# A change to a kernel

A Trainium2 kernel in Tile. Each change is traced through the code before it is run; then its result is given, and at the end why.

## The inputs

From the reference program:

~~~python
D_MODEL = 1024
BATCH = 1
SEQ = 1024
DEPTH = 1
DEC_BATCH = 1
DEC_SEQ = 512
PAST_LEN = 128
M_HEADS = 4
M_HEAD_DIM = 256
M_WIDTH = M_HEADS * M_HEAD_DIM
M_CHUNK = 128
M_CONV = 3
A_PATTERNS = ((128, 1), (512, 4), (2048, 16))
N_GROUPS = 3
A_HEADS = 8
A_HEAD_DIM = 64
A_WIDTH = A_HEADS * A_HEAD_DIM
A_QBLOCK = 64
N_BUCKETS = 32
MAX_DISTANCE = 1024
EPS = 1e-6
N_BRANCHES = 2
IN_SPLITS = (2 * M_WIDTH, M_WIDTH, M_WIDTH, M_WIDTH, 2 * M_HEADS, 2 * M_HEADS,
             3 * N_GROUPS * A_WIDTH, A_WIDTH, N_BRANCHES * D_MODEL)
IN_COLS = sum(IN_SPLITS)
kernel_name = "hybrid_mlstm_dilated_attn_encoder"
_drawn_inputs = setup_inputs
def setup_inputs(seed: int = 0) -> dict:
    key = jax.random.key(seed)
    ks = jax.random.split(key, 14)
    f32 = jnp.float32
    nrm = lambda k_, shape: jax.random.normal(k_, shape, f32)
    return {
        "x_prompt": nrm(ks[0], (BATCH, SEQ, D_MODEL)),
        "x_sample": nrm(ks[1], (DEC_BATCH, DEC_SEQ, D_MODEL)),
        "pre_norm_w": 1.0 + 0.1 * nrm(ks[2], (DEPTH, D_MODEL)),
        "w_in": nrm(ks[3], (DEPTH, D_MODEL, IN_COLS)) * D_MODEL ** -0.5,
        "m_conv_w": nrm(ks[4], (DEPTH, M_CONV, 2 * M_WIDTH)) * M_CONV ** -0.5,
        "m_conv_b": 0.01 * nrm(ks[5], (DEPTH, 2 * M_WIDTH)),
        "m_igate_b": 0.1 * nrm(ks[6], (DEPTH, 2, M_HEADS)),
        "m_fgate_b": jnp.linspace(3.0, 6.0, M_HEADS, dtype=f32)[None, None, :] + 0.1 * nrm(ks[7], (DEPTH, 2, M_HEADS)),
        "m_head_norm_w": 1.0 + 0.1 * nrm(ks[8], (DEPTH, M_HEADS, M_HEAD_DIM)),
        "w_proj_m": nrm(ks[9], (DEPTH, M_WIDTH, D_MODEL)) * M_WIDTH ** -0.5,
        "w_proj_a": nrm(ks[10], (DEPTH, A_WIDTH, D_MODEL)) * A_WIDTH ** -0.5,
        "w_out": nrm(ks[11], (DEPTH, D_MODEL, D_MODEL)) * D_MODEL ** -0.5,
        "post_norm_w": 1.0 + 0.1 * nrm(ks[12], (DEPTH, D_MODEL)),
        "rel_bias_table": 0.5 * nrm(ks[13], (N_BUCKETS, N_GROUPS, A_HEADS)),
    }
def setup_inputs(seed=0):
    import zlib
    import numpy as np
    out = dict(_drawn_inputs(seed))
    spreads = {}
    factors = {'m_conv_b': 8.0, 'm_igate_b': 42.989}
    for name, (base, spread) in spreads.items():
        noise = np.random.default_rng([zlib.crc32(name.encode()), seed]).standard_normal(out[name].shape)
        drawn = base * np.exp(spread * noise) if base else spread * noise
        out[name] = __import__('jax').numpy.asarray(drawn.astype(out[name].dtype))
    for name, factor in factors.items():
        out[name] = (out[name] * factor).astype(out[name].dtype)
    return out
~~~

## The kernel

This version passes the check below. Parts that the changes do not touch are left out, as marked.

~~~python
import itertools
import math
from contextlib import ExitStack
import numpy as np
import concourse.bass as bass
import concourse.tile as tile
from concourse import mybir
from concourse.masks import make_identity
import concourse._compat as _compat
def _quiet(msg, *args, **kwargs):
    kwargs.pop("level", None)
_compat.warn_once_per_call_stack = _quiet
# ... lines 13 to 19 left out
PSUM = bass.MemoryType.PSUM
P = 128
D = 1024
KT = D // P
BLK = 512
# ... lines 25 to 34 left out
VW = 322
# ... lines 36 to 55 left out
        self.S, self.x, self.y, self.n, self.nblk, self.name = S, x, y, S // P, S // BLK, name
        t = lambda shape, what, dt=F32: dram.tile(shape, dt, name=f"{what}_{name}")
        self.qk = t([16, P, S], "qk")
# ... lines 59 to 70 left out
        self.bufs = [{F32R: b, F32: b.bitcast(F32)} for b in bufs]
# ... lines 72 to 128 left out
class Net:
# ... lines 130 to 137 left out
    def pool(self, stack, name, bufs, side, space=None):
        kw = {} if space is None else {"space": space}
        return stack.enter_context(self.tc.tile_pool(name=name, bufs=bufs, side=side, reuse_waits="tile", **kw))
    def mm3(self, out, lhs, rhs, start, stop):
        nc = self.nc
        (lh, ll), (rh, rl) = lhs, rhs
        nc.tensor.matmul(out, lh, rh, start=start, stop=False)
        nc.tensor.matmul(out, lh, rl, start=False, stop=False)
        nc.tensor.matmul(out, ll, rh, start=False, stop=stop)
# ... lines 147 to 163 left out
    def spread(self, rounds):
        self.pace = -(-len(self.queued) // rounds)
    def need(self, group):
        while any(g == group for g, _ in self.queued):
            self.fetch(*self.queued.pop(0)[1])
# ... lines 169 to 171 left out
    def take(self, name, dt=F32R, cols=2048):
        width = 2064 if name[0] == "V" else 2048
        return self.arena.tile([P, width], F32R, name=name, bufs=1)[:, :cols].bitcast(dt)
    def load_w(self, src, kt=KT, cols=P):
        raw = self.wraw.pop(0)
# ... lines 177 to 179 left out
    def split_w(self, raw, n):
        nc = self.nc
        self.flush(lambda p: p[1] == ("w", id(raw)))
        hi, lo = self.wsplit.pop(0)
# ... lines 184 to 203 left out
    def small(self, pool):
# ... lines 205 to 243 left out
    def parts(self, hl, k, x, on=None):
        hi, lo = hl[0][:, k], hl[1][:, k]
        end = self.nc.scalar.activation(hi, x[:, k], AF.Copy)
        low = (on or self.nc.vector).tensor_sub(lo, x[:, k], hi.bitcast(F32))
        if on is not None:
            self.aside = low
        return end
# ... lines 251 to 282 left out
    def short_values(self, T, H, load, vw, sb, ps, r, first, places):
        nc = self.nc
        N = 4 * VW
        fetch = lambda b: [nc.sync.dma_start(raws[b % 2][:, kh], self.a["w_vp"][b // 2, b % 2, kh]) for kh in range(2)]
        raws = first
        for b in range(8):
            raw = raws[b % 2]
            banks = [ps.tile([P, BLK], F32, name="d") for _ in range(4)]
            split = []
            for kh in range(2):
                hi, lo = places.pop(0) if places else (vw.tile([P, N], F32R, name=x, bufs=2) for x in ("vhi", "vlo"))
                with self.tc.high_priority():
                    parts = 4 if b == 0 else 1
# ... lines 296 to 341 left out
    def value_group(self, g, T, H, sb, us, co, ps, late=None, more=None, turn=None):
        nc = self.nc
        store = nc.sync.dma_start
        N = 4 * VW
# ... lines 346 to 350 left out
        def split(x, at=None, parts=1):
            hi, lo = at or place()
# ... lines 353 to 367 left out
        def out(t, blk, jc, c):
            r = slice(blk * BLK + t * P, blk * BLK + (t + 1) * P)
            c0 = 2 * VW * g + VW * jc
            lo, hi = c0, c0 + VW
# ... lines 372 to 434 left out
    def pair_split(self, x, hl):
        n = x.shape[1]
        hi, lo = hl[:, 0], hl[:, 1]
# ... lines 438 to 459 left out
    def unit_pair(self, weights, H, sb, cp, ps):
        nc = self.nc
        wa, wb, (a11, a12), (s1, s2), s, places, (u2, u3) = weights
        split = self.pair_split
# ... lines 464 to 469 left out
        s3, a22 = split(wb, places[0])
# ... lines 471 to 473 left out
        nc.scalar.activation(u2, m1, AF.Copy)
# ... lines 475 to 478 left out
        m7 = product(T3, s3)
# ... lines 480 to 485 left out
        s4, = split(s[:, 1:2], places[1])
# ... lines 487 to 489 left out
    def conv_unit(self, u, T, raw, w):
        nc, S = self.nc, T.S
        cw = self.cw[:, u]
        nc.gpsimd.memset(raw[:, 0:1], 0.0)
        nc.gpsimd.memset(raw[:, S + 1:S + 2], 0.0)
        y, th = w(), w()
        nc.scalar.activation(y, raw[:, 0:S], AF.Identity, scale=cw[:, 0:1], bias=cw[:, 3:4])
        for i in (1, 2):
            nc.vector.scalar_tensor_tensor(y, raw[:, i:i + S], cw[:, i:i + 1], y, op0=OP.mult, op1=OP.add)
# ... lines 499 to 501 left out
        self.put(("qk", T.S, u), T.qk[u], y, y)
# ... lines 503 to 512 left out
    def gated(self, T, i, g):
        nc = self.nc
        nc.scalar.activation(g, g, AF.Copy, scale=self.hnw[:, i:i + 1])
        self.put(("G", T.S, i), T.G[i], g, g, nc.scalar)
    def att_unit(self, j, c, T, w):
        nc, S = self.nc, T.S
        keys, g = j >= 12, j % 12 // 4
        dil = min(DILS[g], S // P)
        hi, lo = w(F32R), w(F32R)
        if g == 0 and not keys:
            parts = [(hi[:, :S - 64], lo[:, :S - 64], c[:, 64:]), (hi[:, S - 64:], lo[:, S - 64:], c[:, :64])]
        else:
            by = lambda z: z.rearrange("p (r i) -> p r i", r=dil)
            parts = [(by(hi), by(lo), c.rearrange("p (i r) -> p r i", r=dil))]
        for h, l, x in parts:
            nc.scalar.activation(h, x, AF.Copy, scale=1.0 if keys else 0.125)
            nc.vector.scalar_tensor_tensor(l, x, 1.0 if keys else 0.125, h.bitcast(F32), op0=OP.mult, op1=OP.subtract)
        self.put(("aqk", T.S, j), T.aqk[0, j], hi.bitcast(F32), hi)
        self.put(("aqk", T.S, j), T.aqk[1, j], lo.bitcast(F32), lo)
    def hold_input(self):
        self.hT = [[self.take(f"H{2 * q + i}").rearrange("p (k t) -> p k t", k=4) for i in range(2)] for q in range(2)]
    def short_input(self, xt):
        for q in range(2):
            for k in range(4):
                end = self.parts(self.hT[q], k, xt[q], None if q else self.nc.gpsimd)
# ... lines 538 to 543 left out
    def unit(self, u, use):
        def make(weights):
            w = weights()
            ps = self.dense()
            for k in range(KT):
                c = slice(k * P, (k + 1) * P)
                h = self.hT[k // 4]
                self.mm3(ps, (w[0][:, c], w[1][:, c]), (h[0][:, k % 4], h[1][:, k % 4]), k == 0, k == KT - 1)
                if k == KT - 1:
                    use(ps)
                yield
        return Unit([(self.a["w_in"][u],)], make)
    def short_units(self, T):
        nc = self.nc
        w = lambda dt=F32: self.sw(dt)
        kept = {}
        def conv(u):
            def use(p):
                self.sg()
                nc.scalar.activation(self.sraw[:, 1:1 + BLK], p, AF.Copy)
                self.conv_unit(u, T, self.sraw, w)
            return self.unit(u, use)
        def z_unit(i):
            def use(p):
                kept[i] = self.silu(p, None, w)
            return self.unit(U_MZ + i, use)
        def o_unit(i):
            def use(p):
                self.gated(T, i, self.silu(p, kept.pop(i), w))
# ... lines 573 to 586 left out
        pair = lambda u: [att(u), att(12 + u)]
        gates = [gate(br, ct) for ct in range(8) for br in (1, 0)]
        units = [x for u in range(4) for x in pair(u)] + [az(i) for i in range(4)] + gates[:12]
# ... lines 590 to 593 left out
        return units + [x for u in range(4, 12) for x in pair(u)] + gates[12:]
# ... lines 595 to 605 left out
    def lanes(self, T, sb, bank):
# ... lines 607 to 611 left out
        p = bank()
# ... lines 613 to 633 left out
        end = slice(P - 1, P)
# ... lines 635 to 637 left out
        p = bank()
# ... lines 639 to 658 left out
        p = bank()
# ... lines 660 to 669 left out
        for d in range(2):
            s = slice(32 * d, 32 * d + 32)
# ... lines 672 to 676 left out
            r = slice(32 * d, 32 * d + 4 * n)
            for j, x in enumerate((mn, wn)):
                self.put(("rw", T.S), T.rw[4 * d:4 * d + 4, :, j].rearrange("h c p -> (h c) p"), x[r], x)
        yield
        p = bank()
        nc.tensor.transpose(p[:, 0:P], q1, self.ident)
        nc.tensor.transpose(p[:, P:P + L], fl, self.ident[:L, :L])
        nc.vector.tensor_copy(T.col.rearrange("p q r -> p (q r)"), p[:, 0:192])
        yield
    def ml_load(self, T, h):
        nc, S, n, b = self.nc, T.S, T.n, h % 2
        if S == BLK:
            qk = self.take(f"Q{b}", F32).rearrange("p (x c s) -> p x c s", x=2, c=2)
            q, k = qk[:, 0], qk[:, 1]
        else:
            q, k = (self.take(f"{x}{b}", F32).rearrange("p (c s) -> p c s", c=2) for x in "QK")
        for z, u in ((q, U_MQ), (k, U_MK)):
            for c in range(2):
                self.queue(("qk", h), ("qk", S, u + 2 * h + c), z[:, c], T.qk[u + 2 * h + c])
        v = []
        both = [self.take(f"V{b}a", cols=2064)] if S == BLK else [self.take(f"V{b}{x}", cols=2064) for x in "ab"]
        for i, x in enumerate([both[0][:, :1032], both[0][:, 1032:]] if S == BLK else both):
            x = x.rearrange("p (n c) -> p n c", c=258)
            with self.tc.issue_after(self.aside.ins):
                if i:
                    nc.gpsimd.memset(x[:, :, 256:258].bitcast(F32), 0.0)
                else:
                    for c in range(2):
                        nc.gpsimd.memset(x[:, :, 256 + c:257 + c].bitcast(F32), 1.0 - 2 * c)
            for c in range(0, n, 4):
                self.queue(("v", h), ("vs", S, h), x[:, c:c + 4, :256].bitcast(F32),
                           T.vs[i, c * P:(c + 4) * P, 256 * h:256 * h + 256].rearrange("(n p) c -> p n c", p=P))
            v.append(x)
        return {"q": q, "k": k, "v": v, "C": [None, None]}
    def mlstm(self, T, fill, steps, first, banks, lead, after, beside=()):
        nc = self.nc
        S, n = T.S, T.n
        rounds = [(h, i, d) for h in range(4) for i in range(n) for d in range(2)]
        head, made, turns, rws = {0: first}, {}, {}, {}
        beside = iter(beside)
        self.lag = 2 if n > 4 else 3
        with ExitStack() as stack:
            sb = self.pool(stack, "ml" + T.name, 2, "right")
            ps = self.ml_ps = self.pool(stack, "ml_ps" + T.name, 2, "right", PSUM)
            bank = {"a": lambda: ps.tile([P, 4, P], F32, name="a"), "num": lambda: ps.tile([P, 512], F32, name="num"),
                    "kv": lambda: ps.tile([P, 2, 512], F32, name="kv", bufs=1)}
            spare = {b: bank[b]() for b in banks}
            psum = lambda b: spare.pop(b, None) if b in spare else bank[b]()
# ... lines 725 to 734 left out
            x0 = self.take("X0", F32)
            hacc = x0[:, :n * 256].rearrange("p (n c) -> p n c", c=256)
            G = (x0[:, 2 * S:4 * S] if S == BLK else self.take("X1", F32)).rearrange("p (c s) -> p c s", c=2)
            fill.stage(steps, lead + len(rounds) + n // 4 + 4)
            def prepare(h):
                self.need(("qk", h))
                x = head[h]
                qT, kT = x["q"], x["k"]
                for c0 in range(0, n, 4):
                    p = psum("a")
# ... lines 745 to 752 left out
                    else:
                        nc.scalar.activation(s0, p, AF.Copy)
# ... lines 755 to 758 left out
                    for c in (c0, c0 + 2):
                        cs = slice(c * P, (c + 2) * P)
                        p = psum("a")
# ... lines 762 to 764 left out
                        self.copied = nc.scalar.activation(kT[:, :, cs], p.rearrange("p (a x) d -> p a (x d)", a=2), AF.Copy)
# ... lines 766 to 773 left out
            def front(k):
                h, i, d = rounds[k]
                x = head[h]
                c = i if d == 0 else n - 1 - i
                cs = slice(c * P, (c + 1) * P)
# ... lines 779 to 781 left out
                rm = sb.tile([P, P], F32, name="rm")
                with self.tc.issue_after(self.copied.ins) if k < 2 else ExitStack():
                    nc.scalar.activation(rm, rw[:, 0], AF.Exp, scale=-1.0, bias=uc)
                s = st[0][h % 2][:, c] if d == 0 else st[1][h % 2][c // 4][:, c % 4]
                nc.vector.scalar_tensor_tensor(rm, rm, 1.0, s, op0=OP.min, op1=OP.mult)
                sch = sb.tile([P, P], F32R, name="sch")
                scl = sb.tile([P, P], F32R, name="scl")
                nc.scalar.activation(sch, rm, AF.Copy)
                nc.gpsimd.tensor_sub(scl, rm, sch.bitcast(F32))
                m = made[k] = {"rw": rw, "sc": (sch, scl), "fl": flc}
                if i > 0:
# ... lines 793 to 796 left out
                    with self.tc.issue_after(self.copied.ins) if k < 4 else ExitStack():
                        nc.scalar.activation(qh, qw, AF.Copy)
                    nc.gpsimd.tensor_sub(ql, qw, qh.bitcast(F32))
                    m["q"] = (qh, ql)
                if i < n - 1:
# ... lines 802 to 804 left out
                    nc.scalar.activation(kh, kc, AF.Copy, scale=wsc)
                    nc.vector.scalar_tensor_tensor(kl, kc, wsc, kh.bitcast(F32), op0=OP.mult, op1=OP.subtract)
                    m["k"] = (kh, kl)
            def core(k):
                h, i, d = rounds[k]
                x, m = head[h], made.pop(k)
                c = i if d == 0 else n - 1 - i
                cs = slice(c * P, (c + 1) * P)
                rw = m["rw"]
                v = (x["v"][0][:, c], x["v"][1][:, c])
                if i == d == 0:
                    self.need(("v", h))
                C = x["C"]
                pn = psum("num")
                self.mm3(pn[:, :258], m["sc"], v, True, i == 0)
                fill(1 / 3)
                if i < n - 1:
                    kh, kl = m["k"]
                    pc = psum("kv")
                    for ct in range(2):
                        self.mm3(pc[:, ct, :258], (kh[:, ct], kl[:, ct]), v, True, True)
                    fill(1 / 3)
                if i > 0:
                    qh, ql = m["q"]
                    _, ch, cl = C[d]
                    for ct in range(2):
                        self.mm3(pn[:, :258], (qh[:, ct], ql[:, ct]), (ch[:, ct], cl[:, ct]), False, ct == 1)
                if i < n - 1:
# ... lines 833 to 836 left out
                    else:
                        cf = C[d][0]
# ... lines 839 to 841 left out
                    nc.scalar.activation(ch, cf, AF.Copy)
                    C[d] = (cf, ch, cl)
                r = sb.tile([P, 4], F32, name="r", bufs=4)
                hs = hacc[:, c]
                with self.tc.high_priority():
                    nc.vector.tensor_scalar(r[:, 1:2], pn[:, 256:257], m["fl"], pn[:, 257:258], op0=OP.max, op1=OP.max)
                    last = nc.vector.reciprocal(r[:, 2:3], r[:, 1:2])
                    if i < n // 2:
                        nc.scalar.activation(hs, pn[:, :256], AF.Copy, scale=r[:, 2:3])
# ... lines 851 to 861 left out
                nc.scalar.activation(hn, hs, AF.Copy, scale=r[:, 3:4])
                def turn():
                    self.need(("G", h))
                    ph = psum("a")
# ... lines 866 to 876 left out
            self.need(("qk", 0))
# ... lines 878 to 880 left out
            self.spread(lead)
# ... lines 882 to 888 left out
            for k, (h, i, d) in enumerate(rounds):
                self.lag = 2 if k < len(rounds) - 4 else 4
                self.tick()
                if i == (n > 4) and d == (n <= 4):
                    if h < 3:
                        head[h + 1] = self.ml_load(T, h + 1)
                        self.spread(n - 2 if n > 4 else 1)
                    else:
                        after()
                        self.spread(2 * n - 4)
# ... lines 899 to 904 left out
                if k + 1 < len(rounds):
# ... lines 906 to 911 left out
                next(beside, None)
            for k in sorted(turns):
# ... lines 914 to 916 left out
                next(beside, None)
            self.flush(lambda p: p[1][0] == "ym")
    def lanes_short(self, T, sb, bank):
# ... lines 920 to 923 left out
        p = bank()
# ... lines 925 to 957 left out
        for d in range(2):
            s = slice(32 * d, 32 * d + 32)
# ... lines 960 to 965 left out
        p = bank()
# ... lines 967 to 970 left out
    def mlstm_short(self, T, fill, steps, first, banks, lead, after, beside=()):
        nc = self.nc
        S, n = T.S, T.n
        rounds = [(h, i) for h in range(4) for i in range(n)]
        head, made, turns, ms, sums = {0: first}, {}, {}, {}, {}
        beside = iter(beside)
        self.lag = 3
# ... lines 978 to 985 stand in the diff
            hn_of = Rot(self, [sb.tile([P, 256], F32, name=f"hn{i}", bufs=1) for i in range(4)])
            ym_of = Rot(self, [sb.tile([P, 256], F32, name=f"ym{i}", bufs=1) for i in range(3)])
# ... lines 988 to 993 stand in the diff
                    self.fetch(("rw", S), ms[h, d], T.rw[4 * d + h][None].to_broadcast([P, BLK]))
            def load_G(h):
                for c in range(2):
# ... lines 997 to 1003 stand in the diff
                    row = ms[h, d][:, i * P:(i + 1) * P]
                    nc.vector.tensor_tensor(w[:, b0:b0 + m], u[:, :, None].to_broadcast([P, m, P]),
                                            row[:, None, :].to_broadcast([P, m, P]), op=OP.subtract)
                    sg = 1 if d == 0 else -1
# ... lines 1008 to 1028 stand in the diff
            def core(k, d):
                h, i = rounds[k]
                self.need(("v", h))
                sch, scl = made[k]
                v = head[h]["v"]
                js = list(range(i + 1) if d == 0 else range(i, n))
                pn = psum("num")
                for j in js:
                    self.mm3(pn[:, :258], (sch[:, j + d], scl[:, j + d]), (v[0][:, j], v[1][:, j]), j == js[0], j == js[-1])
# ... lines 1038 to 1041 left out
                with self.tc.high_priority():
# ... lines 1043 to 1045 left out
                    if d == 0:
                        nc.scalar.activation(hs, pn[:, :256], AF.Copy, scale=r[:, 2:3])
# ... lines 1048 to 1053 left out
                    nc.scalar.activation(hn, hs, AF.Copy, scale=r[:, 6:7])
                def turn():
                    self.need(("G", h))
                    ph = psum("a")
                    ym = ym_of()
                    for ct in range(2):
                        nc.tensor.transpose(ph[:, ct], hn[:, ct * P:(ct + 1) * P], self.ident)
                    y = ym.rearrange("p (c s) -> p c s", c=2)
                    nc.vector.tensor_mul(y, ph[:, :2], G[h % 2][:, :, i * P:(i + 1) * P])
                    self.put(("ym", S, h), T.ym[2 * h:2 * h + 2, :, i * P:(i + 1) * P].rearrange("c p s -> p c s"), y, ym)
                turns[k] = turn
# ... lines 1065 to 1076 stand in the diff
                self.tick()
# ... lines 1078 to 1095 stand in the diff
                core(k, 0)
                fill(1 / 3)
                next(beside, None)
                self.tick()
                fill(2 / 3)
                if k != 1:
                    turns.pop(k - 1, lambda: None)()
                core(k, 1)
                fill(1 / 3)
                next(beside, None)
            for k in sorted(turns):
# ... lines 1107 to 1109 left out
                next(beside, None)
            self.flush(lambda p: True)
    def att_load(self, T, u):
        nc = self.nc
        g, pr = divmod(u, 4)
        S, n, dil = T.S, T.n, min(DILS[g], T.n)
        wide = S // dil > P
        A, B = slice(0, 64), slice(64, P)
        kept = None if wide else self.narrow.get((S, u % 2))
        half = lambda x, i: x[:, i % 2 * 2 * S:(i % 2 + 1) * 2 * S]
        if S == BLK:
            if u == 0:
                self.qs, self.avs = self.take("Q0"), self.take("X1", F32)
            q, v = half(self.qs, u), half(self.avs, u // 2)
            kk = kept
            if kk is None:
                kk = self.take(f"V{u % 2}a")
                kk = [kk[:, 2 * S * i:2 * S * (i + 1)] for i in range(2)]
        else:
            if pr % 2 == 0:
                self.avs = self.take(f"K{u // 2 % 2}", F32)
            q, v = self.take(f"Q{u % 2}"), self.avs
            kk = kept or [self.take(f"V{u % 2}{x}") for x in "ab"]
        if not wide:
            self.narrow[S, u % 2] = kk
# ... lines 1135 to 1137 left out
        if wide:
            kk = [x.rearrange("p (h s) -> p h s", h=2) for x in kk]
            for hh, rows in enumerate((A, B)):
                self.queue(("att", u), ("aqk", S, u), q[rows, hh].bitcast(F32), qd[0, rows])
                self.queue(("att", u), ("aqk", S, u), q[(B, A)[hh], hh].bitcast(F32), qd[1, rows])
                for to in (A, B):
                    for i in range(2):
                        self.queue(("att", u), ("aqk", S, u + 12), kk[i][to, hh].bitcast(F32), kd[i, rows])
            k = [x[:, hh] for x in kk for hh in range(2)]
        else:
            k = [x.rearrange("p (n b s) -> p n b s", n=n, b=2) for x in kk]
            self.queue(("att", u), ("aqk", S, u), q.bitcast(F32), qd.rearrange("a p s -> p a s"))
            for side, rows in enumerate((A, B)):
                for i in range(2):
                    if kept is None:
# ... lines 1153 to 1176 left out
    def attention(self, T, u, qkv, bias, sb, ps):
        nc = self.nc
        g, pr = divmod(u, 4)
        S, n, dil = T.S, T.n, min(DILS[g], T.n)
# ... lines 1181 to 1205 left out
        elif wide:
# ... lines 1207 to 1217 left out
        def stages(turned, qp, kp, kt, bt, dst):
            nk = len(kt)
            qs = slice(qp, qp + P)
            ts = {}
            def products():
                lg = self.bank("lg")
                if wide:
                    ts["lg"] = [lg[:, 0], lg[:, 1]]
                    runs = [(0, kp, W)] if kp + W <= S else [(0, kp, P), (P, 0, P)]
                    for hh in range(2):
                        for c, k0, w in runs:
                            for z in (k[hh], k[2 + hh]):
                                nc.tensor.matmul(lg[:, hh, c:c + w], q[hh][:, qs], z[:, k0:k0 + w], start=z is k[hh],
                                                 stop=z is not k[hh])
                else:
                    kk = [z[:, kt[0]].rearrange("p a j -> p (a j)") for z in k]
                    ts["lg"] = [lg[:, 0, :P], lg[:, 0, P:2 * P]]
                    self.mm3(lg[:, 0], (q[0][:, qs], q[1][:, qs]), kk, True, True)
# ... lines 1236 to 1246 left out
            def turn():
                pp = self.bank("pt")
# ... lines 1249 to 1252 left out
                if turned:
                    nc.scalar.activation(pt, pp[:, :2 * nk], AF.Copy)
                else:
                    nc.vector.tensor_copy(pt, pp[:, :2 * nk])
            def output():
                pt, ot = ts["pt"], ts["ot"]
                po = self.bank("o").rearrange("p a b -> p (a b)")
# ... lines 1260 to 1263 left out
                nc.scalar.activation(ot[:, :128], po[:, :128], AF.Copy)
                for p0, cnt, row, stp in dst:
                    self.put(("og", S), og[row:row + (cnt - 1) * stp + 1:stp], ot[p0:p0 + cnt], ot)
            return products, softmax, turn, output
        return [stages(i % 2, *x) for i, x in enumerate(tiles)]
    def attend(self, T, fill, steps, first, banks, outs, after=None, beside=None, at=()):
# ... lines 1270 to 1272 left out
        with ExitStack() as st:
            ps = self.pool(st, "at_ps" + T.name, 2, "right", PSUM)
            sb = self.pool(st, "at" + T.name, 2, "right")
            shape = {"lg": [P, 2, 256], "pt": [P, 4, P], "o": [P, 4, P]}
            make = lambda b: ps.tile(shape[b], F32, name=b, bufs=1 if b == "o" and T.n <= 4 else 2)
            spare = {b: make(b) for b in banks}
            self.bank = lambda b: spare.pop(b) if b in spare else make(b)
# ... lines 1280 to 1284 left out
            if T.n <= 4:
                self.third, self.fill = lambda: ps.tile([P, BLK], F32, name="dense3", bufs=1), fill
            def ready(u):
# ... lines 1288 to 1292 left out
                return self.attention(T, u, first if u == 0 else self.att_load(T, u), bias, sb, ps)
            self.later = {}
            coming = ready(0)
            self.need(("table", 0))
            for i in range(12):
# ... lines 1298 to 1300 left out
                for j, t in enumerate(now):
                    if j == 1:
                        if i < 11:
                            coming = ready(i + 1)
                            self.spread(T.n - 1 if i else 5 if T.n > 4 else 1)
                        elif after:
                            after()
                            self.spread(T.n + 1)
# ... lines 1309 to 1332 left out
    def combine(self, T, bank, cs, ys, sb, azs, slow):
# ... lines 1334 to 1341 left out
        def weigh(t):
            c = cs[t % 2]
            w = sb.tile([P, 4, 8], F32, name="cw8", bufs=2)
            den, mx = c[:, :, :, 128:130], c[:, :, :, 130:132]
            top = by(w[:, 3:4])[:, 0]
            nc.vector.tensor_tensor(top, mx[:, 0], mx[:, 1], op=OP.max)
            nc.vector.tensor_tensor(top, top, mx[:, 2], op=OP.max)
            nc.vector.tensor_sub(by(w[:, :3]), mx, top[:, None].to_broadcast([P, 3, 4, 2]))
            nc.scalar.activation(w[:, :3], w[:, :3], AF.Exp)
            wd = sb.tile([P, 3, 8], F32, name="wd8", bufs=2)
            nc.vector.tensor_tensor(by(wd), by(w[:, :3]), den, op=OP.mult)
            nc.vector.tensor_add(wd[:, 0], wd[:, 0], wd[:, 1])
            nc.vector.tensor_add(wd[:, 0], wd[:, 0], wd[:, 2])
            nc.vector.reciprocal(wd[:, 1], wd[:, 0])
            nc.vector.scalar_tensor_tensor(w[:, :3], w[:, :3], 0.5, wd[:, 1][:, None, :].to_broadcast([P, 3, 8]), op0=OP.mult,
                                           op1=OP.mult)
            return w[:, :3]
# ... lines 1359 to 1403 left out
    def split(self, T, b, row, places, halves):
# ... lines 1405 to 1436 left out
    def branches(self, T, b, odd, before):
# ... lines 1438 to 1444 left out
        def proj_m(weights):
            m2[:] = [self.place(1 - odd, i, F32) for i in (0, 2)]
            gate(1, 0)
            for ct in range(KT):
                wm = weights()
                pm = self.dense()
                for k in range(KT):
                    c = slice(k * P, (k + 1) * P)
                    hi, lo = yb[k // 4]
# ... lines 1454 to 1483 left out
        for i, (which, bufs) in enumerate(self.xo_bufs):
# ... lines 1485 to 1490 left out
    def final(self, T, b):
        nc, a = self.nc, self.a
        m = self.rows[T, b] = []
        def make(weights):
# ... lines 1495 to 1520 left out
            for slot in range(2 * 8 + 2):
                for i in (slot // 2 - 1, slot // 2):
# ... lines 1523 to 1532 left out
                    for k in (2 * kp, 2 * kp + 1):
                        hi, lo = m[k // 4]
# ... lines 1535 to 1547 left out
STEPS = (210, 202, 164, 290, 86)
def body(tc, a):
    N = Net(tc, a)
    nc = tc.nc
    (x1, y1), (x2, y2) = a["runs"]
    with ExitStack() as st:
        st.enter_context(tc.manual_schedule(engines={mybir.EngineType.PE}))
        pool = lambda name, bufs, **kw: st.enter_context(tc.tile_pool(name=name, bufs=bufs, side="left", **kw))
        N.const = pool("const", 1)
        N.dram = dram = st.enter_context(tc.tile_pool(name="dram", bufs=1, space=DRAM))
        A = Tokens(dram, 1024, a[x1], a[y1], "a")
        B = Tokens(dram, 512, a[x2], a[y2], "b")
# ... lines 1560 to 1562 left out
        ps = N.pool(sps, "ps", 8, "left", PSUM)
        with ExitStack() as s1:
# ... lines 1565 to 1568 left out
            with ExitStack() as sv:
                vw = N.pool(sv, "vw", 1, "left")
                s3, s4 = ExitStack(), ExitStack()
                xp, p0 = N.pool(s3, "x", 1, "left"), N.pool(s4, "p0", 1, "right")
                hold = lambda m: [place(x, m) for x in "hl"]
                HB = [hold(T4), hold(B22)]
# ... lines 1575 to 1583 left out
                def scale(i):
                    x = (B.x, A.x, A.x[BLK:])[i]
# ... lines 1586 to 1588 left out
                def spread(i):
                    d = [p0.tile([P, P], F32, name="dg", bufs=4) for _ in range(4)]
                    for t in range(4):
                        nc.vector.tensor_scalar(d[t], N.ident, r[4 * i + t][:, 2:3], None, op0=OP.mult)
                    N.row_of(ps, d, R[i])
                nc.scalar.dma_start(N.prew, a["prewc"])
                nc.scalar.activation(r[11], N.ones[:, :4], AF.Copy)
                p = ps.tile([P, BLK], F32, name="d")
                for _ in range(9):
                    nc.tensor.matmul(p[:, :P], N.ones, N.ones, start=True, stop=True)
                for j in range(2):
                    for k in range(4):
                        c = slice(k * VW, (k + 1) * VW)
                        nc.sync.dma_start(xb[j][:, k], a[x2 + "_t"][0, j, :, k])
                        nc.sync.dma_start(first[0][:, j, c], a["w_vp"][0, 0, j][:, c])
                def load(j, k):
                    if k < 4:
                        hi, lo, w = HB[j][0][:, k], HB[j][1][:, k], N.prew[:, 4 * j + k:4 * j + k + 1]
                        nc.scalar.activation(hi, xb[j][:, k], AF.Copy, scale=w)
                        nc.vector.scalar_tensor_tensor(lo, xb[j][:, k], w, hi.bitcast(F32), op0=OP.mult, op1=OP.subtract)
                    elif k == 4:
# ... lines 1610 to 1620 left out
                N.gate_tile(B, N.const)
                steps = N.short_values(B, HB, load, vw, p0, ps, r, first, places)
                next(steps)
                N.small(N.const)
                N.gate_tile(A, N.const)
# ... lines 1626 to 1629 left out
                spread(1)
# ... lines 1631 to 1637 left out
                for b, _ in enumerate(steps):
                    if b == 0:
                        spread(2)
                    with tc.issue_after(N.low.ins):
                        next(combos)
                    if b == 2:
                        with tc.issue_after(N.low.ins):
                            spread(0)
# ... lines 1646 to 1650 left out
                s3.close()
# ... lines 1652 to 1658 left out
                more, turn = N.pool(sv, "more", 1, "left"), itertools.cycle(range(5))
                values = [N.value_group(g, A, H, vw, us, co, ps, late if g == 3 else None, more, turn) for g in range(4)]
# ... lines 1661 to 1663 left out
                with ExitStack() as s4:
                    lanes = N.lanes(A, N.pool(s4, "lane", 1, "right"), lambda: ps.tile([P, BLK], F32, name="d"))
# ... lines 1666 to 1672 left out
                    N.bias_tables(N.pool(s4, "tab", 1, "right"), ps, dram)
                for _ in range(7):
                    next(values[3])
            with ExitStack() as s4:
                sb = N.pool(s4, "pairs", 1, "left")
# ... lines 1678 to 1685 left out
                with ExitStack() as s3:
                    cp = N.pool(s3, "c", 3, "right")
                    wk = N.pool(s3, "work", 4, "right")
# ... lines 1689 to 1694 left out
                    for kind, i in todo:
                        weights, q = coming or N.pair_weights(*pair_of(kind, i), sb)
                        coming = None
                        c = N.unit_pair(weights, H, sb, cp, ps)
                        v = [x[:, 1:1 + A.S] for x in c]
                        if kind == "att":
                            for j in range(2):
                                N.att_unit(i + j, v[j], A, w)
                        elif kind == "conv":
                            coming = N.pair_weights(*pair_of(*todo[rows + 1]), sb)
                            for j in range(2):
                                N.conv_unit(i + j, A, c[j], w)
                        elif kind == "zo":
                            N.gated(A, i, N.silu(v[1], N.silu(v[0], None, w), w))
                        else:
                            for j in range(2):
                                nc.sync.dma_start(A.az[i + j], N.silu(v[j], None, w))
# ... lines 1712 to 1717 left out
                def gates(j, c):
                    for i in range(2):
                        z = c[i][:, 1:1 + A.S]
                        nc.scalar.activation(z, z, AF.Tanh, scale=0.5)
                        nc.scalar.dma_start(A.gt[1 - j // 4, j % 4 * 2 + i], z)
                for j in range(8):
                    u = (U_GA if j < 4 else U_GB) + j % 4 * 2
                    c = N.unit_pair(N.pair_weights(u, u + 1, sb)[0], H, sb, cp, ps)
# ... lines 1726 to 1732 left out
        with ExitStack() as s1:
            s1.enter_context(tc.manual_schedule(engines={mybir.EngineType.PE, mybir.EngineType.SP}))
            N.defer = True
            ring = N.pool(s1, "ring", 1, "left")
            N.wraw = [ring.tile([P, RING], F32, name=f"wraw{i}") for i in range(2)]
            N.wsplit = [[ring.tile([P, RING], F32R, name=f"w{x}{i}") for x in "hl"] for i in range(3)]
            N.arena = N.pool(s1, "arena", 1, "left")
            for x in ("X0", "X1", "Q1"):
                N.take(x)
            N.hold_input()
            short = N.short_units(B)
            N.last = (B, 0)
            finals = [N.final(*x) for x in ((A, 0), (A, 1), (B, 0))]
            units = short[:-4] + N.branches(A, 0, 0, short[-4:])
            units += N.branches(A, 1, 1, finals[:1]) + N.branches(B, 0, 0, finals[1:2]) + finals[2:]
            fill = Fill(N, units)
            N.low_on.append(nc.gpsimd)
            with tc.high_priority():
                fill.load()
            sps.close()
            N.ps_d = N.pool(st, "ps_d", 2, "left", PSUM)
# ... lines 1754 to 1757 left out
            for x in ("K1", "V1a", "V1b", "Q0", "K0", "V0a", "V0b"):
                N.take(x)
            keep.close()
            tables = N.pool(s1, "bias", 1, "left")
            N.bias_bufs = [tables.tile([P, BLK], F32R, name=f"bias{i}") for i in range(4)]
            N.wraw.insert(0, tables.tile([P, RING], F32, name="wraw2"))
            kept = {}
            def hold(name, make):
                def go():
                    kept[name] = make()
                return go
            with ExitStack() as s2:
# ... lines 1770 to 1773 left out
                head = N.ml_load(A, 0)
                N.mlstm(A, fill, STEPS[0], head, ("a", "num", "kv"), 6,
                        hold("qkv", lambda: N.att_first(A)))
                with ExitStack() as s3:
                    lanes = N.lanes_short(B, N.pool(s3, "lane2", 1, "right"), lambda: N.bank("o").rearrange("p a b -> p (a b)"))
                    N.attend(A, fill, STEPS[1], kept["qkv"], ("pt", "o", "lg"), 10, hold("head", lambda: N.ml_load(B, 0)),
                             lanes, range(44, 96, 4))
                    for _ in lanes:
# ... lines 1782 to 1791 stand in the diff
                    N.flush(lambda p: True)
                fill.until(SHORT)
            extra = [N.take(x) for x in ("X0", "Q1")]
            N.wsplit[:0] = [[x[:, 1024 * i:1024 * (i + 1)] for i in range(2)] for x in extra]
            fill.ahead = 3
            N.osb = N.pool(s1, "out", 1, "left")
            N.rows_in = [N.sraw[:, :BLK]] + [N.osb.tile([P, BLK], F32, name=f"ymr{i}") for i in range(4)]
            N.xo_bufs = [(i, [N.osb.tile([P, BLK], F32, name=f"xo{i}{j}") for j in range(2)]) for i in range(2)]
            N.postw = N.osb.tile([P, D], F32, name="postw")
            nc.sync.dma_start(N.postw, a["postw"][0:1].to_broadcast([P, D]))
            N.attend(B, fill, STEPS[3], kept["qkv"], ("lg", "o", "pt"), 10)
            end = N.pool(s1, "end", 1, "right")
            N.xo_bufs.insert(0, ("late", [end.tile([P, BLK], F32, name=f"xo2{i}") for i in range(2)]))
            with ExitStack() as s2:
                cmb_ps = N.pool(s2, "cmb_ps", 2, "right", PSUM)
                azs = [end.tile([P, BLK], F32, name=f"az{i}") for i in range(2)]
                mixed = N.combine(B, lambda: cmb_ps.tile([P, 4, P], F32, name="tp2"), ("V0a", "V1a"),
                                  ("X1", "Q0"), N.osb, azs, False)
                next(mixed)
                fill.stage(STEPS[4], 3 * B.n + 6)
# ... lines 1812 to 1863 left out
~~~

## The check

Each version is built for the chip and then run in the instruction-level simulator with its race detector on. The run must end, and the outputs must be finite and agree with the reference within bounds. A version can fail by a data race, a semaphore race, a deadlock, NaN or inf, wrong values, a read of memory that it has not written, or a refusal by the build. The simulator fills memory that was never written with NaN and refuses most reads of bytes that still belong to an earlier tile. Tile gives a tile its slot at its first write; tiles of one tag take their slots in the order in which the code first writes them, while other ready work may be reordered; a deadlock over slots is found when the kernel is built.

## Change 1, to the kernel above

~~~diff
--- before.py
+++ after.py
@@ -978,8 +978,10 @@
         with ExitStack() as stack:
             sb = self.pool(stack, "ml" + T.name, 2, "right")
             ps = self.ml_ps = self.pool(stack, "ml_ps" + T.name, 2, "right", PSUM)
-            bank = {"a": lambda: ps.tile([P, 4, P], F32, name="a"),
+            bank = {"pair": lambda: ps.tile([P, n, 2, P], F32, name="pair", bufs=1),
                     "num": lambda: ps.tile([P, 512], F32, name="num", bufs=4)}
+            bank["a"] = lambda: bank["num"]().rearrange("p (a b) -> p a b", b=P)
+            self.ml_bank = bank["a"]
             spare = {b: bank[b]() for b in banks}
             psum = lambda b: spare.pop(b, None) if b in spare else bank[b]()
             rw_of = Rot(self, [sb.tile([P, BLK], F32, name=f"rw{i}", bufs=1) for i in range(4)])
@@ -988,6 +990,7 @@
             x0 = self.take("X0", F32)
             G = [x0[:, 2 * S * i:2 * S * (i + 1)].rearrange("p (c s) -> p c s", c=2) for i in range(2)]
             fill.stage(steps, lead + 2 * len(rounds) + 4)
+            highs, split = [self.take("X1"), self.high], {}
             def rows(h):
                 for d in range(2):
                     ms[h, d] = rw_of()
@@ -997,7 +1000,7 @@
                     self.queue(("G", h), ("G", S, 2 * h + c), G[h % 2][:, c], T.G[2 * h + c])
             def weigh(k):
                 h, i = rounds[k]
-                w = made[k] = sb.tile([P, n + 1, P], F32, name="rm")
+                w = made[k] = sb.tile([P, n + 1, P], F32, name="rm", bufs=3)
                 for d in range(2):
                     b0, c0, m = (0, 0, i + 1) if d == 0 else (i + 1, i, n - i)
                     u = T.col[:, c0:c0 + m, 32 * d + h]
@@ -1008,21 +1011,36 @@
                     nc.gpsimd.affine_select(out=w[:, i + d], in_=w[:, i + d], pattern=[[sg, P]], compare_op=OP.is_ge, fill=NEG,
                                             base=0, channel_multiplier=-sg)
                 nc.scalar.activation(w, w, AF.Exp)
+            def parts(h):
+                self.need(("qk", h))
+                raw, hi = self.take(f"Q{h % 2}"), highs[h % 2]
+                for c in (2, 0, 3, 1):
+                    z = slice(c * S, (c + 1) * S)
+                    nc.scalar.activation(hi[:, z], raw[:, z].bitcast(F32), AF.Copy)
+                    nc.gpsimd.tensor_sub(raw[:, z], raw[:, z].bitcast(F32), hi[:, z].bitcast(F32))
+                split[h] = [[z[:, 2 * x * S:2 * (x + 1) * S].rearrange("p (c s) -> p c s", c=2) for z in (hi, raw)] for x in range(2)]
+            def products(k):
+                h, i = rounds[k]
+                q, kk = split[h]
+                p = psum("pair")
+                qs = slice(i * P, (i + 2) * P)
+                for j in range(n):
+                    js = slice(j * P, (j + 1) * P)
+                    for ct in range(2):
+                        self.mm3(p[:, j].rearrange("p a b -> p (a b)"), [z[:, ct, js] for z in kk], [z[:, ct, qs] for z in q],
+                                 ct == 0, ct == 1)
+                with self.tc.high_priority():
+                    for x in range(2):
+                        w, e = made[k + x], i + x
+                        nc.vector.tensor_mul(w[:, :e + 1], w[:, :e + 1], p[:, :e + 1, x])
+                        nc.vector.tensor_mul(w[:, e + 1:], w[:, e + 1:], p[:, e:, x])
             def front(k):
-                h, i = rounds[k]
-                self.need(("qk", h))
-                q, kk = head[h]["q"], head[h]["k"]
+                if k % 2 == 0:
+                    products(k)
                 w = made[k]
-                p = psum("a")
-                for j in range(n):
-                    for ct in range(2):
-                        nc.tensor.matmul(p[:, j], kk[:, ct, j * P:(j + 1) * P], q[:, ct, i * P:(i + 1) * P], start=ct == 0,
-                                         stop=ct == 1)
                 sch = sb.tile([P, n + 1, P], F32R, name="sch")
                 scl = sb.tile([P, n + 1, P], F32R, name="scl")
                 with self.tc.high_priority():
-                    nc.vector.tensor_mul(w[:, :i + 1], w[:, :i + 1], p[:, :i + 1])
-                    nc.vector.tensor_mul(w[:, i + 1:], w[:, i + 1:], p[:, i:])
                     nc.scalar.activation(sch, w, AF.Copy)
                 nc.gpsimd.tensor_sub(scl, w, sch.bitcast(F32))
                 made[k] = sch, scl
@@ -1065,12 +1083,14 @@
             rows(0)
             self.need(("qk", 0))
             self.need(("v", 0))
+            parts(0)
             load_G(0)
             weigh(0)
+            weigh(1)
             fill(lead)
             next(beside, None)
             front(0)
-            weigh(1)
+            weigh(2)
             fill(2)
             next(beside, None)
             for k, (h, i) in enumerate(rounds):
@@ -1078,18 +1098,18 @@
                 if i == 0:
                     if h < 3:
                         rows(h + 1)
-                elif i == 1:
-                    if h < 3:
                         head[h + 1] = self.ml_load(T, h + 1)
                         load_G(h + 1)
                         self.spread(4)
-                    else:
-                        after()
-                        self.spread(4)
+                elif i == 1 and h == 3:
+                    after()
+                    self.spread(4)
+                elif i == 2 and h < 3:
+                    parts(h + 1)
                 if k + 1 < len(rounds):
                     front(k + 1)
-                if k + 2 < len(rounds):
-                    weigh(k + 2)
+                if k + 3 < len(rounds):
+                    weigh(k + 3)
                 fill(2 / 3)
                 if k == 2:
                     turns.pop(0)()
@@ -1782,10 +1802,11 @@
                         pass
                     N.flush(lambda p: p[1][0] == "rw")
                 with ExitStack() as s3:
+                    N.high = N.pool(s3, "high", 1, "left").tile([P, 4 * BLK], F32R, name="high")
                     small = N.pool(s3, "mix", 1, "right")
                     azs = [small.tile([P, BLK], F32, name=f"az{i}") for i in range(2)]
-                    beside = N.combine(A, lambda: N.ml_ps.tile([P, 4, P], F32, name="a"), ("V0b", "V1b"), ("K0", "K1"), small, azs, True)
-                    N.mlstm_short(B, fill, STEPS[2], kept["head"], ("num", "a"), 1,
+                    beside = N.combine(A, lambda: N.ml_bank(), ("V0b", "V1b"), ("K0", "K1"), small, azs, True)
+                    N.mlstm_short(B, fill, STEPS[2], kept["head"], ("num", "pair"), 3,
                             hold("qkv", lambda: N.att_first(B)), beside)
                     for _ in beside:
                         pass
~~~

### Trace

1. The hunks, in order.
- H1: PSUM tag "a" (bufs 2) is replaced by "pair" `[P, n, 2, P]`, bufs 1; `bank["a"]` now draws from tag "num" (bufs 4); `self.ml_bank` is exported.
- H2: `highs = [self.take("X1"), self.high]`.
- H3: tag "rm" goes to bufs 3.
- H4: new `parts(h)` splits q and k into hi and lo through `self.take(f"Q{h % 2}")`; new `products(k)` serves two rounds; `front` loses its matmuls.
- H5: the prologue adds `parts(0)` and `weigh(1)`, and weighs 2 after `front(0)`.
- H6: `ml_load` moves to i == 0, `parts(h + 1)` runs at i == 2, `weigh` looks three rounds ahead.
- H7: new pool "high", `combine` uses `ml_bank`, spares are ("num", "pair"), lead is 3.

2. PSUM space. With n = 4, "pair" is 4 × 2 × 128 × 4 = 4096 bytes per partition, two banks. Before: "a" 2 banks plus "num" 4 banks, 6. After: "pair" 2 plus "num" 4, also 6. With `ps_d` at 2 the total stays 8.

3. Matmul outputs in "pair". `p[:, j]` is 256 fp32 columns, 1024 bytes at offsets 0, 1024, 2048, 3072, so none crosses a bank. Groups j = 0, 1 share the first bank. Does j = 1's `start` spoil j = 0? The Trainium skill, "PSUM — Partial Sum Buffer", states that a first matmul clears written-bits and not data, and that matmuls complete in program order. All six matmuls of j = 0 precede j = 1, so its sum is finished and kept.

4. Indices of `products`. It is called for even k only, so i is 0 or 2 and `qs` is 0:256 or 256:512, inside S = 512. For e = 0: `w[:, :1]` with `p[:, :1, 0]`, `w[:, 1:]` (4 blocks) with `p[:, 0:, 0]` (4). For e = 3: `w[:, :4]` with `p[:, :4, 1]`, `w[:, 4:]` (1) with `p[:, 3:, 1]` (1). Each `tensor_mul` has one PSUM input on VectorE, which is legal.

5. Liveness of "rm". Order: weigh 0, weigh 1, front 0, weigh 2; trip k = 0: front 1, weigh 3; k = 1: front 2 (`products(2)` needs `made[2]`, `made[3]`, both present), weigh 4. Tile w0 is last read in front 0, so weigh 3 takes its slot; w1 is last read in front 1, so weigh 4 takes that one. At k = 12 weigh 15 runs; k = 13 runs front 14, which needs 14 and 15. Three slots suffice. `weigh(4)` now comes at k = 1 and needs `ms[1, d]`, which `rows(1)` fetched at k = 0.

6. "num" shared with transposes. `pn` is read within `core`, `ph` is read by `tensor_mul` within `turn`. No printed line holds a "num" tile across rounds. The body of `combine` that uses `ml_bank` is left out.

7. Operands of `parts`. `hi` is F32R written by a ScalarE Copy from an F32 view; `raw[:, z]` is F32R written by GpSimd from two SBUF inputs, no PSUM operand. Both `mm3` operands are F32R views of shape 128 × 128 and 128 × 256. The layout c = 0, 1 for q and 2, 3 for k agrees with `rearrange("p (x c s) -> p x c s", x=2, c=2)`. `highs[0]` and `N.high` are first written by the activation and read afterwards. `hi` of head 0 is rewritten by `parts(2)` at k = 6, after `products(2)` at k = 1 has read it.

8. What does `raw` name? `take` is `self.arena.tile([P, width], F32R, name=name, bufs=1)[:, :cols].bitcast(dt)`. No cache stands in it; every call makes a new tile on the tag's single slot. In `ml_load`, `qk = self.take(f"Q{b}", F32)` makes tile T1 of tag "Q0", and `self.queue(("qk", h), ...)` directs the four DMAs into `z[:, c]`, views of T1. In `parts(0)`, `self.take(f"Q{h % 2}")` makes tile T2 of the same tag. T2 is not `head[0]["q"]`.

9. Who writes T2 before its first read? The first instruction touching it is `nc.scalar.activation(hi[:, z], raw[:, z].bitcast(F32), AF.Copy)` with c = 2, columns 1024:1536, a read. The first write is the next line, `tensor_sub(raw[:, z], raw[:, z]..., ...)`, which itself reads the same unwritten columns. `self.need(("qk", h))` only issues fetches into T1. So nothing writes those bytes under T2. With bufs 1, T2 can only lie on the slot of T1, whose bytes the DMAs wrote for T1.

10. Could the hand-over be legal? T1 has lost its only printed reader, since `q, kk = head[h]["q"], head[h]["k"]` was removed from `front`; it is released once its DMAs end. The release frees the slot but does not make T1's data T2's. The simulator refuses most reads of bytes that still belong to an earlier tile. The passing code's repeated takes in the printed lines (`x0`, `self.qs`, `kk`) are filled by queued DMAs or writes under the new tile; the early `N.take(x)` loops discard their tiles unread.

11. A build-time alternative. A tile gets its slot at its first write, here the `tensor_sub`, which depends on `hi` from the activation that reads T2. How the builder treats a read before any write is not printed, and the Trainium skill does not say. A refusal or a slot cycle is possible but rests on no visible line.

12. Remaining places. `ml_load(T, h + 1)` at i == 0 takes "V1a" and "Q1" at k = 0; for h + 1 = 2 at k = 4 it takes "V0a" while head 0's last `core` ran at k = 3, so the readers come earlier in the code. "Q0" was last read by `products(2)`. SBUF grows by 8192 bytes ("high") and 2560 bytes (third "rm" slot), 10752 in all; some of the kernel's other tiles are left out and the total cannot be formed. `parts(1)`, `parts(2)`, `parts(3)` repeat the fault of step 9.

13. Weighing. PSUM count, indices and "rm" slots close. The fault certain on every schedule is the activation in `parts(0)` reading T2, a new tile of tag "Q0" that nothing has written and whose bytes still belong to an earlier tile. A build refusal for space or for the unwritten tile would come earlier but is not shown by the printed lines. The forecast is a refused read of another tile's bytes at the start of `mlstm_short`.

Verdict before the run: it reads memory that it has not written, or goes out of bounds (chance of passing: 6 in 100).

### Result

The version read memory that it had not written, or went out of bounds.

~~~text
RuntimeError: Attempt to read data for sbuf tensor Q0_16312 (id: 1920) accessed memory that's potentially conflicting with
  - Q0_11889 (line 174, 
~~~

## Trying a fix

Steps 8 to 10 found this fault: `Q0_16312` is the tile that `parts(0)` takes, `Q0_11889` an earlier one of the same tag, and line 174 is the `return` of `take`; the message is cut there. `parts` must receive the loaded tile itself.

~~~diff
--- before.py
+++ after.py
@@ -687,7 +687,9 @@
         nc, S, n, b = self.nc, T.S, T.n, h % 2
         if S == BLK:
-            qk = self.take(f"Q{b}", F32).rearrange("p (x c s) -> p x c s", x=2, c=2)
+            raw = self.take(f"Q{b}")
+            qk = raw.bitcast(F32).rearrange("p (x c s) -> p x c s", x=2, c=2)
             q, k = qk[:, 0], qk[:, 1]
         else:
+            raw = None
             q, k = (self.take(f"{x}{b}", F32).rearrange("p (c s) -> p c s", c=2) for x in "QK")
         for z, u in ((q, U_MQ), (k, U_MK)):
@@ -708,5 +710,5 @@
                            T.vs[i, c * P:(c + 4) * P, 256 * h:256 * h + 256].rearrange("(n p) c -> p n c", p=P))
             v.append(x)
-        return {"q": q, "k": k, "v": v, "C": [None, None]}
+        return {"q": q, "k": k, "v": v, "C": [None, None], "raw": raw}
     def mlstm(self, T, fill, steps, first, banks, lead, after, beside=()):
         nc = self.nc
@@ -1014,5 +1016,5 @@
             def parts(h):
                 self.need(("qk", h))
-                raw, hi = self.take(f"Q{h % 2}"), highs[h % 2]
+                raw, hi = head[h]["raw"], highs[h % 2]
                 for c in (2, 0, 3, 1):
                     z = slice(c * S, (c + 1) * S)
~~~

The DMAs, the split and the products now use one tile per head, so each read sees its own loaded bytes, for all four heads. `highs` is written before it is read and needs no edit. No space is added, and the build already accepted the pools. The remaining risk is what the stop hid: `G` is queued one trip earlier, though behind the q, k and v fetches, and `combine` shares the four "num" slots in left-out lines. A pass is likely. Chance of passing: 85 in 100.

The patched version passed the check.

The run confirms the cause and clears both risks of the forecast, the earlier `G` queueing and the shared "num" slots, in the simulator; the patched version was not run on a chip. The patch cures the fault, gives up no part of the change and adds no tile. `parts` alone could have been mended, with F32R views of `head[h]["q"]` and `head[h]["k"]`; that form was not run.

## Why change 1 failed

The rule comes from the check and shows in the message: most reads of bytes that still belong to an earlier tile are refused, and this one was. `take` stands in the passing kernel too; there `front` read `head[h]["q"]` and `head[h]["k"]`, views of the tile that the DMAs filled.

On a chip, the slot would hold the right q and k only if the read is ordered after those DMAs, and no printed line shows that order (not run).

The trace in hindsight. Steps 8 and 9 decided it, and they hold. The result settles step 11, since the build neither refused the unwritten tile nor found a slot cycle, and it settles the space doubt of step 12, since the 10752 added bytes fitted. Step 6 rested on the left-out body of `combine`; the patched version leaves `ml_bank` unchanged and passed in the simulator. The repeats in `parts(1)` to `parts(3)` are the same fault and go with the same line; the trace named no second fault, and the passing run showed none.

To carry over. When a change calls an allocating helper such as `take` again with a tag already in use in order to reach loaded data, check whether the helper returns the old tile or makes a new one, and find the write under the new tile before its first read.
